# A change to a kernel

A Trainium2 kernel in raw Bass. Each change is traced through the code before it is run; then its result is given, and at the end why.

## The inputs

From the reference program:

~~~python
D_MODEL = 1024
BATCH = 1
SEQ = 512
DEPTH = 2
DEC_BATCH = 8
DEC_SEQ = 8
PAST_LEN = 4096
PAGE_SIZE = 128
D_MIX = D_MODEL
LRU_WIDTH = D_MIX // 4
LRU_BLOCKS = 4
LRU_BLOCK_W = LRU_WIDTH // LRU_BLOCKS
LRU_CONV_W = 4
LRU_C = 8.0
SC_WIDTH = D_MIX // 4
SC_CONV_W = 3
MLA_HEADS = 8
QK_NOPE = 64
QK_ROPE = 32
V_HEAD = (D_MIX - LRU_WIDTH - SC_WIDTH) // MLA_HEADS
Q_LORA = 256
KV_LORA = 128
ROPE_THETA = 10000.0
Q_BLOCK = 128
SM_SCALE = (QK_NOPE + QK_ROPE) ** -0.5
N_IN = 2 * LRU_WIDTH + 3 * SC_WIDTH + Q_LORA + KV_LORA + QK_ROPE
N_GROUPS = 4
EXPERTS_PER_GROUP = 4
N_EXPERTS = N_GROUPS * EXPERTS_PER_GROUP
TOP_K = 2
D_FF_EXPERT = D_MODEL // 4
ALPHA = (2 * DEPTH) ** 0.25
BETA = (8 * DEPTH) ** -0.25
LN_EPS = 1e-5
RMS_EPS = 1e-6
kernel_name = "hymba_rglru_sconv_mla_hmoe_step"
~~~

The reference program's inputs, by name, type and shape:

~~~text
x_prompt: float32 [1, 512, 1024]
x_sample: float32 [8, 8, 1024]
cache_ckv: float32 [2, 320, 128, 128]
cache_krope: float32 [2, 320, 128, 32]
state_lru_h: float32 [2, 8, 256]
state_lru_conv: float32 [2, 8, 3, 256]
state_sconv: float32 [2, 8, 2, 256]
page_table: int32 [8, 32]
w_in: float32 [2, 1024, 1696]
lru_conv_w: float32 [2, 4, 256]
lru_conv_b: float32 [2, 256]
lru_gate_x_w: float32 [2, 4, 64, 64]
lru_gate_x_b: float32 [2, 256]
lru_gate_a_w: float32 [2, 4, 64, 64]
lru_gate_a_b: float32 [2, 256]
lru_lambda: float32 [2, 256]
sc_conv_w: float32 [2, 3, 256]
q_norm_g: float32 [2, 256]
kv_norm_g: float32 [2, 128]
w_uq: float32 [2, 256, 768]
w_uk: float32 [2, 128, 8, 64]
w_uv: float32 [2, 128, 8, 64]
w_out: float32 [2, 1024, 1024]
ln_mix_g: float32 [2, 1024]
ln_mix_b: float32 [2, 1024]
router_group_w: float32 [2, 1024, 4]
router_group_b: float32 [2, 4]
router_expert_w: float32 [2, 1024, 16]
router_expert_b: float32 [2, 16]
w_gate: float32 [2, 16, 1024, 256]
w_up: float32 [2, 16, 1024, 256]
w_down: float32 [2, 16, 256, 1024]
ln_ffn_g: float32 [2, 1024]
ln_ffn_b: float32 [2, 1024]
~~~

## The kernel

This version passes the check below. Parts that the changes do not touch are left out, as marked.

~~~python
from contextlib import ExitStack
import numpy as np
import concourse.bass as bass
from concourse import mybir
F32 = mybir.dt.float32
I32 = mybir.dt.int32
ALU = mybir.AluOpType
ACT = mybir.ActivationFunctionType
AX = mybir.AxisListType.X
P = 128
D = 1024
DEPTH = 2
SEQ = 512
NB = 8
NS = 8
NTOK = SEQ + NB * NS
TILES = 5
HALF = NTOK // 2
KC = D // P
# ... lines 20 to 23 left out
PAST, PAGE = 4096, 128
# ... lines 25 to 28 left out
NE, FF = 16, 256
C = 128
SCALE = QK ** -0.5
ALPHA = (2 * DEPTH) ** 0.25
LN_EPS, RMS_EPS = 1e-5, 1e-6
MORE = (NTOK - 1) // C
ORDER = [0, 1, 2, 4, 3]
EARLY = 3
# ... lines 37 to 41 left out
LP = 604
# ... lines 43 to 50 stand in the diff
LOADS = [10, 9, 9, 9, 10, 10]
# ... lines 52 to 57 left out
def rows(t):
    return P if t < 4 else NTOK - SEQ
def cols(t):
    return slice(P * t, P * t + rows(t))
# ... lines 62 to 68 left out
class Own:
    def __init__(self, eng, sem, base=0):
        self.eng, self.sem, self.base, self.n = eng, sem, base, 0
    def __call__(self, ins):
        self.n += 1
        ins.then_inc(self.sem, 1)
    def settle(self):
        self.eng.wait_ge(self.sem, self.base + self.n)
    def link(self, ins):
        self(ins)
        self.settle()
def build(nc, a, o):
    ctx = ExitStack()
    with ctx:
# ... lines 83 to 94 stand in the diff
        scattered2 = ctx.enter_context(nc.semaphore("scattered2"))
        g_loaded = [ctx.enter_context(nc.semaphore(f"g_loaded{i}")) for i in range(4)]
        per_layer = {}
        def sem(name, signals):
            s = ctx.enter_context(nc.semaphore(name))
            per_layer[s.num] = signals
# ... lines 101 to 107 stand in the diff
        conv_ready, gate_made, gate_taken = sem("conv_ready", 2), sem("gate_made", 4), sem("gate_taken", 4)
# ... lines 109 to 121 left out
        idx_ready = sem("idx_ready", 1)
# ... lines 123 to 130 stand in the diff
        y_made, y_taken = sem("y_made", 5), sem("y_taken", 5)
# ... lines 132 to 141 stand in the diff
        ye_stored = [sem("ye_stored0", 16 * 8), sem("ye_stored1", 16 * 8)]
# ... lines 143 to 147 left out
        X = sb("X", [P, TILES, D])
# ... lines 149 to 154 left out
        KRT = sb("KRT", [ROPE, NTOK])
        wq_mem = sb("wq_mem", [P, 2 * D])
# ... lines 157 to 167 stand in the diff
        first_row = sb("first_row", [P, 1])
        idx_f = sb("idx_f", [P, NB * CHUNKS])
# ... lines 170 to 177 left out
        PS = ctx.enter_context(nc.psum_tensor("PS", [P, 8, 512], F32))
        xT = xt_mem[:, :].rearrange("p (c t) -> p c t", c=KC)
# ... lines 180 to 189 left out
        ln_rows = wq_mem[:, :].rearrange("p (a n) -> p a n", a=2)
        ident = const[:, C_ID:C_ID + P]
        tri = const[:, C_TRI:C_TRI + P]
        ones = const[:, C_ONE:C_ONE + P]
# ... lines 194 to 198 left out
        limits = const[:, C_LIM:C_LIM + MORE]
        pri = const[:, C_PRI:C_PRI + NE]
# ... lines 201 to 206 stand in the diff
            assert at[0] <= 17800, at[0]
            return arena[:, at[0] - n:at[0]]
        def v3(ap, k):
            return ap.rearrange("p (a b) -> p a b", a=k)
        PT = v3(take(TILES * 416), TILES)
# ... lines 212 to 244 left out
        xe_at = at[0]
        XE = v3(take(2 * D), 2)
        XET = take(2 * D).rearrange("p (b k n) -> p b k n", b=2, k=KC)
# ... lines 248 to 253 stand in the diff
        rt_at = [g_at]
# ... lines 255 to 260 left out
        GE, EL, EQ, POSF, DG = r5(4), r5(NE), r5(NE), r5(NE), r5(5)
        MM = r_take(3 * TILES * NE).rearrange("p (k t e) -> p k t e", k=3, t=TILES)
# ... lines 263 to 275 left out
        BN = sb("BN", [P, 2, 16])
        LSUM = sb("LSUM", [P, 4, NH])
        RL = sb("RL", [P, 4, NH])
        eps = sb("eps", [P, 3])
# ... lines 280 to 296 left out
        def lay(ap, l):
            sub = ap[bass.ds(l, 1)]
            names = "bcdef"[:len(ap.shape) - 1]
            return sub.rearrange(f"a {names[0]} {' '.join(names[1:])} -> (a {names[0]}) {' '.join(names[1:])}")
# ... lines 301 to 308 left out
        def load_params(eng, l):
            eng.dma_start(par[:, :, :], lay(a["par"], l)).then_inc(par_loaded, 16)
            eng.dma_start(gatew[:, :, :, :], lay(a["gatew"], l)).then_inc(par_loaded, 16)
            eng.dma_start(kvg[:, :], lay(a["kvg"], l).partition_broadcast(P)).then_inc(par_loaded, 16)
            eng.dma_start(w_ukT[:, :, :], lay(a["w_ukT"], l)).then_inc(par_loaded, 16)
# ... lines 314 to 326 stand in the diff
                sp.dma_start(slab(n % RING), lay(a["w_in"], l)[:, n, :]).then_inc(ring_loaded[n % RING], 16)
            for n in range(RING):
                w_in_load(0, n)
            for l in range(DEPTH):
                def w_out_load(n):
                    sp.dma_start(w_outs[n], lay(a["w_out"], l)[:, n, :]).then_inc((ring_loaded[5], wo_loaded, wo_loaded, ring_loaded[4])[n], 16)
# ... lines 333 to 341 left out
                sp.dma_start(slab(0), lay(a["w_in"], l)[:, 6, :]).then_inc(ring_loaded[0], 16)
                if l == 0:
                    sp.wait_ge(zero_ready, 1)
                    sp.dma_start(xs.rearrange("(p k) (j n) -> p (k j) n", p=P, n=256),
                                 zero[:, :].unsqueeze(1).to_broadcast([P, SLOTS // P * 4, 256])).then_inc(xs_zeroed, 16)
                    sp.dma_start(ys[NE * C:SLOTS, :].rearrange("(p k) (j n) -> p (k j) n", p=P, n=256),
                                 zero[:, :].unsqueeze(1).to_broadcast([P, OVER * C // P * 4, 256])).then_inc(xs_zeroed, 16)
                sp.wait_ge(norm_ready, count(l, norm_ready, TILES + 1))
                sp.dma_start(lay(o["ckv_p"], l).rearrange("b (t p) r -> p (b t) r", p=P), CKV[:, 0:4, :]).then_inc(out_stored, 16)
                sp.dma_start(lay(o["kr_p"], l).rearrange("b (t p) r -> p (b t) r", p=P), KR[:, 0:4, :]).then_inc(out_stored, 16)
                sp.dma_start(lay(o["ckv_s"], l).rearrange("b s r -> (b s) r"), CKV[0:64, 4, :]).then_inc(out_stored, 16)
                sp.dma_start(lay(o["kr_s"], l).rearrange("b s r -> (b s) r"), KR[0:64, 4, :]).then_inc(out_stored, 16)
# ... lines 354 to 359 left out
                    sp.dma_start(dst, ST2[at0:at0 + n, :]).then_inc(out_stored, 16)
# ... lines 361 to 366 stand in the diff
                for i in range(4):
# ... lines 368 to 376 left out
                sp.dma_start(ln_rows, lay(a["ln_mix"], l).partition_broadcast(P)).then_inc(ln_loaded, 16)
# ... lines 378 to 387 left out
                def xe_load(e, q):
                    sp.dma_start(XE[:, q, :], xs.rearrange("(e s) d -> e s d", s=C)[bass.ds(e, 1)].rearrange("e s d -> (e s) d")
                                 ).then_inc(xe_loaded[q], 16)
                def ye_store(e, q):
                    sp.wait_ge(ye_act, count(l, ye_act, e + 1))
                    sp.wait_ge(ye_dve, count(l, ye_dve, e + 1))
                    sp.sem_inc(held, 1)
                    sp.dma_start(ys.rearrange("(e s) d -> e s d", s=C)[bass.ds(e, 1)].rearrange("e s d -> (e s) d"),
                                 YE[:, q, :]).then_inc(ye_stored[q], 16)
                def moe_step(e, q, load_x=True, load_gu=True, load_dn=True):
                    if load_x:
                        sp.wait_ge(xet_made, count(l, xet_made, 2 * e + 2))
                        sp.sem_inc(held, 1)
                        xe_load(e + 2, q)
                    if load_gu:
                        sp.wait_ge(gu_made, count(l, gu_made, e + 1))
                        sp.sem_inc(held, 1)
                        for k in range(2):
                            expert_load(e + 2, 3 * q + k, k)
                    if load_dn:
                        sp.wait_ge(dn_made, count(l, dn_made, 2 * e))
                        sp.sem_inc(held, 1)
# ... lines 410 to 416 stand in the diff
# ... lines 417 to 424 left out
                sp.wait_ge(scattered2, l * (16 * 2 * EARLY) + 16 * 2 * EARLY)
                sp.sem_inc(held, 1)
# ... lines 427 to 522 left out
        def _(act):
            own = Own(act, act_own)
            for l in range(DEPTH):
# ... lines 526 to 555 left out
                act.activation(RST, SSQ, ACT.Sqrt, bias=eps[:, 0:1]).then_inc(rms_ready, 1)
# ... lines 557 to 559 left out
                def fm_copy(m):
                    act.wait_ge(fm_made, count(l, fm_made, m + 1))
                    j = m % 2
                    if m >= 6:
                        f = ACT.Gelu_apprx_tanh if m < 8 else ACT.Copy
                        act.activation(catT[:, m - 6, 0:HALF], PS[:, m % 2, 0:HALF], f)
                        act.activation(catT[:, m - 6, HALF:NTOK], PS[:, 2 + m % 2, 0:HALF], f).then_inc(fm_act, 1)
                    else:
                        act.activation(z_pad[:, j, 2:2 + HALF], PS[:, m % 2, 0:HALF], ACT.Copy)
                        act.activation(z_pad[:, j, 2 + HALF:2 + SEQ], PS[:, 2 + m % 2, 0:SEQ - HALF], ACT.Copy)
# ... lines 570 to 576 stand in the diff
# ... lines 577 to 674 left out
                for n in range(1, HALVES + 1):
                    for g in range(4):
                        ptd_copy(4 * (n - 1) + g)
                    if n == HALVES:
# ... lines 679 to 685 stand in the diff
                        o0_copy(n - 1)
                def norm(p):
                    r = rows(ORDER[p])
                    act.wait_ge(var_ready, count(l, var_ready, p + 1))
                    act.activation(BN[0:r, p % 2, 14:15], BN[0:r, p % 2, 13:14], ACT.Sqrt, bias=eps[0:r, 1:2]).then_inc(std_ready, 1)
                def x1_copy(p):
                    t = ORDER[p]
                    for half in range(2):
                        act.wait_ge(x1_made, count(l, x1_made, 2 * p + half + 1))
# ... lines 695 to 701 stand in the diff
                act.wait_ge(yc_made, count(l, yc_made, 1))
                act.activation(catT[0:64, 4:8, SEQ:NTOK], v3(PS[0:64, 5, 0:256], 4), ACT.Copy).then_inc(yc_act, 1)
# ... lines 704 to 707 left out
                x1_copy(2)
# ... lines 709 to 717 stand in the diff
                    act.wait_ge(xet_made, count(l, xet_made, 2 * e + 1))
                    act.activation(XET[:, q, 0:4, :], v3(PS[:, 0, :], 4), ACT.Copy).then_inc(xet_act, 1)
                def silu(e, q):
                    act.wait_ge(gu_made, count(l, gu_made, e + 1))
                    act.activation(SG[:, q, :], PS[:, 2 + q, 0:2 * C], ACT.Silu).then_inc(silu_ready, 1)
# ... lines 723 to 745 left out
                with act.If(n_over > 0):
                    with act.Fori(0, n_over) as i:
# ... lines 748 to 750 left out
                        act.activation(SG[:, 0, :], PS[:, 2, 0:2 * C], ACT.Silu).then_inc(ov_act[l], 1)
# ... lines 752 to 754 left out
            for t in range(TILES):
                act.wait_ge(var_ready, 2 * TILES * DEPTH - TILES + t + 1)
                act.activation(BN[0:rows(t), t % 2, 14:15], BN[0:rows(t), t % 2, 13:14], ACT.Sqrt, bias=eps[0:rows(t), 2:3]
# ... lines 758 to 775 stand in the diff
# ... lines 776 to 786 left out
                dve.sem_inc(ssq_ready, 1)
# ... lines 788 to 795 left out
# ... lines 796 to 802 stand in the diff
                    own(dve.tensor_scalar(PT[0:r, t, 0:QL], PT[0:r, t, 0:QL], RST[0:r, 2 * t:2 * t + 1], None, ALU.mult))
                    dve.scalar_tensor_tensor(out=CKV[0:r, t, :], in0=PT[0:r, t, QL:QL + R], scalar=RST[0:r, 2 * t + 1:2 * t + 2],
                                             in1=kvg[0:r, :], op0=ALU.mult, op1=ALU.mult).then_inc(norm_ready, 1)
                own.settle()
                dve.sem_inc(norm_ready, 1)
                dve.wait_ge(table_loaded, l * 16 + 16)
# ... lines 809 to 957 left out
                def max_d(n):
                    j, hf = n // 2, n % 2
# ... lines 960 to 966 stand in the diff
                    dve.wait_ge(dnm_ready, count(l, dnm_ready, 2 * j + 2))
                    dve.wait_ge(nmn_ready, count(l, nmn_ready, 1))
                    dve.tensor_reduce(NSD[:, j:j + 1], NM3[:, :, j], AX, ALU.min).then_inc(ns_ready, 1)
                def combine(j):
# ... lines 971 to 974 left out
                    own.link(dve.reciprocal(LD[:, j:j + 1], LD[:, j:j + 1]))
# ... lines 976 to 982 stand in the diff
# ... lines 983 to 1015 left out
                def stats(v, q):
                    bn = BN[0:v.shape[0], q, :]
# ... lines 1018 to 1020 left out
                def gain(n, v, t, q):
                    r = rows(t)
                    bn = BN[0:r, q, :]
# ... lines 1024 to 1026 left out
                    dve.scalar_tensor_tensor(out=X[0:r, t, :], in0=v, scalar=bn[:, 15:16], in1=ln_rows[0:r, 1, :], op0=ALU.mult, op1=ALU.add
                                             ).then_inc(x_ready, 1)
                def residual(p):
                    t = ORDER[p]
                    r = rows(t)
                    dve.wait_ge(y_made, count(l, y_made, p + 1))
                    if t == 4:
                        for q in range(2):
                            part = X[0:64, 4, 512 * q:512 * q + 512]
                            ins = dve.scalar_tensor_tensor(out=part, in0=part, scalar=ALPHA, in1=PS[64 * q:64 * q + 64, 2, :],
                                                           op0=ALU.mult, op1=ALU.add)
                    else:
                        b = 2 * (t % 2) if p < EARLY else 0
                        part = X[:, t, 256:D]
                        dve.wait_ge(y0_taken, count(l, y0_taken, 2))
                        ins = dve.scalar_tensor_tensor(out=part, in0=part, scalar=ALPHA, in1=PS[:, b:b + 2, :].rearrange("p a b -> p (a b)")[:, 256:D],
                                                       op0=ALU.mult, op1=ALU.add)
# ... lines 1044 to 1049 stand in the diff
                    residual(p)
                    t = ORDER[p]
                    gain(p + 1, X[0:rows(t), t, :], t, p % 2)
                norm_mix(0)
                norm_mix(1)
                dve.wait_ge(yc_made, count(l, yc_made, 1))
# ... lines 1056 to 1068 stand in the diff
                    own.link(dve.tensor_reduce(g_max, lg_g, AX, ALU.max))
                    own.link(dve.tensor_tensor(ge, lg_g, g_max.unsqueeze(2).to_broadcast([P, n, 4]), ALU.is_equal))
                    own.link(dve.tensor_tensor(ge, ge, each(pri[:, 0:4], n), ALU.mult))
                    own.link(dve.tensor_reduce(g_top, ge, AX, ALU.max))
                    own.link(dve.tensor_tensor(ge, ge, g_top.unsqueeze(2).to_broadcast([P, n, 4]), ALU.subtract))
                    own.link(dve.scalar_tensor_tensor(out=el.rearrange("p t (g e) -> p t g e", g=4), in0=ge.unsqueeze(3).to_broadcast([P, n, 4, 4]),
                                                      scalar=-NEG, in1=lg_e, op0=ALU.mult, op1=ALU.add))
                    for k, (m, top) in enumerate([(m1, t1), (m2, t2)]):
                        mm = MM[:, k, p0:p1, :]
                        own.link(dve.tensor_reduce(m, el, AX, ALU.max))
                        own.link(dve.tensor_tensor(eq, el, over16(m, n), ALU.is_equal))
                        own.link(dve.tensor_tensor(eq, eq, each(pri, n), ALU.mult))
                        own.link(dve.tensor_reduce(top, eq, AX, ALU.max))
                        own.link(dve.tensor_tensor(mm, eq, over16(top, n), ALU.is_equal))
                        if k == 0:
                            own.link(dve.scalar_tensor_tensor(out=el, in0=mm, scalar=NEG, in1=el, op0=ALU.mult, op1=ALU.add))
                    dve.tensor_tensor(MM[:, 2, p0:p1, :], MM[:, 0, p0:p1, :], MM[:, 1, p0:p1, :], ALU.add).then_inc(m_ready, 1)
                    own(dve.tensor_tensor(DG[:, p0:p1, 0:4], lg_g, g_max.unsqueeze(2).to_broadcast([P, n, 4]), ALU.subtract))
                    own(dve.tensor_tensor(DG[:, p0:p1, 4], m2, m1, ALU.subtract))
                def pick(dst, places, p0, p1):
                    n = p1 - p0
                    both = PICK[:, 0:2 * n * NE].rearrange("p (k t e) -> p k t e", k=2, t=n)
                    own.link(dve.tensor_tensor(both, MM[:, 0:2, p0:p1, :], places.unsqueeze(1).to_broadcast([P, 2, n, NE]), ALU.mult))
# ... lines 1092 to 1098 stand in the diff
                posf, eq = POSF[:, 0:EARLY, :], EQ[:, 0:EARLY, :]
                pos = v3(PS[:, 2, 0:EARLY * NE], EARLY)
                dve.wait_ge(pos_made, count(l, pos_made, 1))
                own(dve.tensor_tensor(posf, pos, each(first_slot, EARLY), ALU.add))
# ... lines 1103 to 1118 stand in the diff
                own.link(dve.scalar_tensor_tensor(out=OB, in0=INC[:, 0:NE], scalar=float(C), in1=gap, op0=ALU.mult, op1=ALU.add))
                own.link(dve.scalar_tensor_tensor(out=eq, in0=pos, scalar=float(C), in1=each(OB, n), op0=ALU.is_ge, op1=ALU.mult))
                own.link(dve.tensor_tensor(posf, posf, eq, ALU.add))
                pick(slot_i[:, :, EARLY:TILES], posf, EARLY, TILES).then_inc(slots_ready, 1)
                posf, eq = POSF[:, 0:EARLY, :], EQ[:, 0:EARLY, :]
# ... lines 1124 to 1200 left out
        def _(pe):
            pe.wait_ge(const_loaded, 16)
            pe.wait_ge(x_loaded, 32)
            for l in range(DEPTH):
                def turn_x(t):
                    r = rows(t)
                    if l > 0:
                        pe.wait_ge(x_ready, count(l, x_ready, t + 1 - TILES))
# ... lines 1209 to 1221 left out
                    narrow(t, slab(1), 256, 160).then_inc(tm_made, 1)
# ... lines 1223 to 1229 stand in the diff
                        for i in range(4):
                            ins = pe.transpose(PS[:, 4 + 2 * (p % 2) + half, P * i:P * i + r], X[0:r, t, 4 * half + i::KC], ident[0:r, 0:r])
                        ins.then_inc(x1_made, 1)
# ... lines 1233 to 1249 left out
                def project(m):
# ... lines 1251 to 1257 left out
                    for lo, n, bank in [(0, HALF, j), (HALF, HALF, 2 + j)]:
                        for c in range(KC):
                            ins = pe.matmul(PS[:, bank, 0:n], w[:, c, P * j:P * j + P], xT[:, c, lo:lo + n], start=(c == 0), stop=(c == KC - 1))
# ... lines 1261 to 1267 stand in the diff
                    for j in range(2):
# ... lines 1269 to 1277 left out
                for t in range(TILES):
# ... lines 1279 to 1284 left out
                    pe.transpose(PS[:, 6 + t % 2, 0:r], CKV[0:r, t, :], ident[0:r, 0:r])
# ... lines 1286 to 1292 stand in the diff
                for j in range(NH // 2):
# ... lines 1294 to 1413 left out
                def score_new():
                    pe.wait_ge(ot_taken, count(l, ot_taken, 4))
# ... lines 1416 to 1422 stand in the diff
                        pe.wait_ge(dpt_taken, count(l, dpt_taken, m - 1))
# ... lines 1424 to 1443 left out
                def turn_pn():
# ... lines 1445 to 1458 stand in the diff
# ... lines 1459 to 1497 left out
                def mix_out(p, quarters=range(1, 4)):
# ... lines 1499 to 1516 left out
# ... lines 1517 to 1525 stand in the diff
                    for p in places_:
                        t = ORDER[p]
                        ins = pe.transpose(PS[0:rows(t), 3, 32 * p:32 * p + 20], LGT[:, cols(t)], ident[0:20, 0:20])
                    ins.then_inc(rt_made, 1)
                def places(p0, p1, at_):
# ... lines 1531 to 1533 left out
                    for p in range(p0, p1 - 1):
                        r, m = rows(ORDER[p]), p1 - 1 - p
# ... lines 1536 to 1541 stand in the diff
# ... lines 1542 to 1546 left out
# ... lines 1547 to 1552 stand in the diff
                turn_l(0, range(EARLY))
                mix_out(4, [2])
                pe.wait_ge(m_ready, count(l, m_ready, 1))
                pe.wait_ge(y_taken, count(l, y_taken, 4))
                places(0, EARLY, 0).then_inc(pos_made, 1)
                mix_out(4, [3])
# ... lines 1559 to 1567 stand in the diff
                          start=False, stop=True, skip_group_check=True)
                counts = PS[:, 2, 128:128 + NE]
# ... lines 1570 to 1576 stand in the diff
                            ins = pe.transpose(PS[:, half, P * i:P * i + C], src[:, 4 * half + i::KC], ident)
                        if ins_sem is xet_made or half == 1:
# ... lines 1579 to 1586 left out
                def down(q, slot, ins_sem):
                    for n in range(2):
# ... lines 1589 to 1591 left out
# ... lines 1592 to 1601 stand in the diff
                        pe.wait_ge(ring_loaded[3 * q + k], loaded(l, 3 * q + k, eload(3 * q + k, i)))
                    pe.wait_ge(xet_act, count(l, xet_act, e + 1))
                    pe.wait_ge(xet_dve, count(l, xet_dve, e + 1))
# ... lines 1605 to 1607 left out
                def d_step(e, q, i):
                    pe.wait_ge(ring_loaded[3 * q + 2], loaded(l, 3 * q + 2, eload(3 * q + 2, i)))
                    pe.wait_ge(h_ready, count(l, h_ready, e + 1))
                    if not isinstance(e, int) or e >= 2:
# ... lines 1612 to 1623 stand in the diff
# ... lines 1624 to 1650 left out
def _constants():
# ... lines 1652 to 1660 left out
    pos = np.concatenate([np.arange(SEQ), PAST + np.arange(NB * NS) % NS, np.zeros(64)]).astype(np.float32)
    freqs = np.float32(10000.0) ** (-np.arange(16, dtype=np.float32) / np.float32(16))
    ang = pos[:, None] * freqs[None, :]
    both = np.concatenate([np.cos(ang), np.sin(ang)], 1).reshape(TILES, P, 32)
# ... lines 1665 to 1669 left out
    c[:, C_PRI:C_PRI + NE] = NE - e
# ... lines 1671 to 1676 stand in the diff
    from concourse.bass_utils import run_bass_kernel_spmd as _run
    g = {k: np.asarray(v) for k, v in inputs.items()}
    L = DEPTH
    arr = {"const": _constants(), "x_prompt": g["x_prompt"], "x_sample": g["x_sample"]}
# ... lines 1681 to 1689 left out
        arr[k] = g[k]
# ... lines 1691 to 1702 left out
    arr["par"] = np.concatenate(rows_, 1).reshape(L, NPAR, 2, P).transpose(0, 3, 2, 1)
# ... lines 1704 to 1710 stand in the diff
                                   g["cache_krope"].reshape(L * n_rows, KEYS_ROW, ROPE)], 2).reshape(L * n_rows, KROW)
# ... lines 1712 to 1723 left out
~~~

## The check

Each version is built for the chip and then run in the instruction-level simulator with its race detector on. The run must end, and the outputs must be finite and agree with the reference within bounds. A version can fail by a data race, a semaphore race, a deadlock, NaN or inf, wrong values, a read of memory that it has not written, or a refusal by the build. The simulator fills memory that was never written with NaN and refuses most reads of bytes that still belong to an earlier tile.

## Change 1, to the kernel above

~~~diff
--- before.py
+++ after.py
@@ -43,8 +43,8 @@
 P_CW, P_CB, P_GXB, P_GAB, P_LAM, P_SW, P_QG, P_H0, P_CS, P_SS = 0, 4, 5, 6, 7, 8, 11, 12, 20, 44
 NPAR = 60
 ST_H, ST_C, ST_S, NST = 0, 9, 36, 54
-C_ID, C_TRI, C_ONE, C_MASK, C_NEW, C_CS, C_SEL, C_P16, C_LIM, C_PRI, C_EC, C_GAP, C_IOTA, NCONST = np.cumsum(
-    [0, 128, 128, 128, 512, 256, 160, 8, 1, 4, 16, 16, 16, 16]).tolist()
+C_ID, C_TRI, C_ONE, C_MASK, C_NEW, C_CS, C_SEL, C_P16, C_LIM, C_PRI, C_EC, C_GAP, C_IOTA, C_ROW, NCONST = np.cumsum(
+    [0, 128, 128, 128, 512, 256, 160, 8, 1, 4, 16, 16, 16, 16, 128]).tolist()
 RING = 6
 SLAB = KC * W
 FIRST_E = 12
@@ -83,12 +83,11 @@
         def sb(name, shape, dt=F32):
             return ctx.enter_context(nc.sbuf_tensor(name, shape, dt))
         lasting = {}
-        for name in ["x_loaded", "table_loaded", "const_loaded", "xs_zeroed", "zero_ready", "dve_start",
-                     "dve_own", "act_own", "held"]:
+        for name in ["x_loaded", "table_loaded", "const_loaded", "xs_zeroed", "zero_ready", "dve_own", "act_own", "held"]:
             lasting[name] = ctx.enter_context(nc.semaphore(name))
         x_loaded, table_loaded, const_loaded = (lasting[n] for n in ["x_loaded", "table_loaded", "const_loaded"])
         xs_zeroed, zero_ready = (lasting[n] for n in ["xs_zeroed", "zero_ready"])
-        dve_start, dve_own, act_own, held = (lasting[n] for n in ["dve_start", "dve_own", "act_own", "held"])
+        dve_own, act_own, held = (lasting[n] for n in ["dve_own", "act_own", "held"])
         ring_loaded = [ctx.enter_context(nc.semaphore(f"ring_loaded{i}")) for i in range(RING)]
         kv_loaded = [ctx.enter_context(nc.semaphore(f"kv_loaded{i}")) for i in range(KVS)]
         scattered = ctx.enter_context(nc.semaphore("scattered"))
@@ -101,7 +100,7 @@
             return s
         def count(l, s, n):
             return l * per_layer[s.num] + n
-        par_loaded, uq_loaded, ln_loaded = sem("par_loaded", 16 * 7), sem("uq_loaded", 16 * 2), sem("ln_loaded", 16 * 2)
+        par_loaded, uq_loaded, ln_loaded = sem("par_loaded", 16 * 8), sem("uq_loaded", 16 * 2), sem("ln_loaded", 16 * 2)
         xt_made, xt_act = sem("xt_made", 10), sem("xt_act", 10)
         fm_made, fm_act, fm_dve = sem("fm_made", 10), sem("fm_act", 6), sem("fm_dve", 4)
         tm_made, tm_taken = sem("tm_made", 5), sem("tm_taken", 5)
@@ -123,8 +122,7 @@
         kt_ready, ds_made, dnm_ready, dp_ready = sem("kt_ready", 32), sem("ds_made", 8), sem("dnm_ready", 8), sem("dp_ready", 8)
         dpt_made, dpt_taken, dpv_made = sem("dpt_made", 32), sem("dpt_taken", 32), sem("dpv_made", 32)
         o0_taken, o1_taken, ns_ready, w3_ready = sem("o0_taken", 4), sem("o1_taken", 4), sem("ns_ready", 4), sem("w3_ready", 4)
-        sn_made, nmn_ready, pn_ready, ptn_made, ptn_taken, on_made = (
-            sem("sn_made", 1), sem("nmn_ready", 1), sem("pn_ready", 4), sem("ptn_made", 1), sem("ptn_taken", 1), sem("on_made", 1))
+        new_made, nmn_ready, pn_ready, ptn_taken = sem("new_made", 3), sem("nmn_ready", 1), sem("pn_ready", 4), sem("ptn_taken", 1)
         wo_loaded = sem("wo_loaded", 16 * 2)
         olt_made, olt_taken = sem("olt_made", 1), sem("olt_taken", 2)
         yc_made, yc_act, yc_dve = sem("yc_made", 1), sem("yc_act", 1), sem("yc_dve", 1)
@@ -132,10 +130,11 @@
         y0_made, y0_taken = sem("y0_made", 2), sem("y0_taken", 2)
         var_ready, std_ready, x_ready = sem("var_ready", 10), sem("std_ready", 10), sem("x_ready", 10)
         x1_made, x1_taken = sem("x1_made", 10), sem("x1_taken", 10)
-        lt_made, lt_taken = sem("lt_made", 2), sem("lt_taken", 2)
-        rt_made, lg_ready, re_ready = sem("rt_made", 2), sem("lg_ready", 1), sem("re_ready", 1)
+        lt_made, lt_taken = sem("lt_made", 1), sem("lt_taken", 1)
+        wg_ready, wg_made, oh_ready = sem("wg_ready", 1), sem("wg_made", 1), sem("oh_ready", 2)
+        rt_made, lg_ready, re_ready = sem("rt_made", 3), sem("lg_ready", 1), sem("re_ready", 1)
         m_ready, pos_made, early_ready, slots_ready = sem("m_ready", 2), sem("pos_made", 2), sem("early_ready", 1), sem("slots_ready", 2)
-        xe_loaded = [sem("xe_loaded0", 16 * 8), sem("xe_loaded1", 16 * 8)]
+        xe_loaded = [sem("xe_loaded0", 16 * 7), sem("xe_loaded1", 16 * 8)]
         xet_made, xet_act, xet_dve = sem("xet_made", 32), sem("xet_act", 16), sem("xet_dve", 16)
         gu_made, silu_ready, h_ready = sem("gu_made", 16), sem("silu_ready", 16), sem("h_ready", 16)
         dn_made, ye_act, ye_dve = sem("dn_made", 32), sem("ye_act", 16), sem("ye_dve", 16)
@@ -157,11 +156,12 @@
         gatew = sb("gatew", [P, 2, 2, P])
         w_ukT = sb("w_ukT", [NOPE, NH, R])
         w_uv = sb("w_uv", [P, NH * VH])
-        wr = sb("wr", [P, KC, 20])
+        wr = sb("wr", [P, KC, 22])
         par = sb("par", [P, 2, NPAR])
         kvg = sb("kvg", [P, R])
         rbias = sb("rbias", [20, 1])
-        const = sb("const", [P, NCONST])
+        rbias_row = sb("rbias_row", [P, 20])
+        const = sb("const", [P, C_ROW])
         zero = sb("zero", [P, 256])
         arena = sb("arena", [P, 17800])
         small = sb("small", [P, 64])
@@ -201,6 +201,7 @@
         first_slot = const[:, C_EC:C_EC + NE]
         gap = const[:, C_GAP:C_GAP + NE]
         iota = const[0:1, C_IOTA:C_IOTA + OVER]
+        slot_row = zero[:, 0:C]
         at = [0]
         def take(n):
             at[0] += n
@@ -248,6 +249,10 @@
         SG = v3(take(2 * 2 * C), 2)
         HT = take(2 * 2 * C).rearrange("p (b k n) -> p b k n", b=2, k=2)
         YE = v3(take(2 * D), 2)
+        OH = v3(arena[:, xe_at:xe_at + TILES * C], TILES)
+        WG = v3(arena[:, xe_at + 5 * D:xe_at + 5 * D + KC * 40], KC)
+        WGS = arena[:, xe_at + 5 * D + 320:xe_at + 5 * D + 360]
+        LG = v3(arena[:, xe_at + 5 * D + 360:xe_at + 5 * D + 400], 2)
         g_at = at[0]
         take(4 * D)
         G = [v3(arena[:, at_:at_ + 2 * D], 2) for at_ in (g_at, g_at + 2 * D, xe_at, xe_at + 2 * D)]
@@ -314,13 +319,14 @@
             eng.dma_start(w_uv[:, :], lay(a["w_uv"], l)).then_inc(par_loaded, 16)
             eng.dma_start(wr[:, :, :], lay(a["wr"], l)).then_inc(par_loaded, 16)
             eng.dma_start(rbias[:, :], lay(a["rbias"], l)).then_inc(par_loaded, 16)
+            eng.dma_start(rbias_row[:, :], lay(a["rbias"], l).rearrange("n a -> (a n)").partition_broadcast(P)).then_inc(par_loaded, 16)
         def load_queries(eng, l):
             eng.dma_start(w_uq, lay(a["w_uq"], l).rearrange("(k p) n -> p k n", p=P)).then_inc(uq_loaded, 16)
             eng.dma_start(w_uk, lay(a["w_uk"], l)).then_inc(uq_loaded, 16)
         block = ctx.enter_context(nc.Block())
         @block.sync
         def _(sp):
-            sp.dma_start(const[:, :], a["const"]).then_inc(const_loaded, 16)
+            sp.dma_start(const[:, :], a["const"][:, 0:C_ROW]).then_inc(const_loaded, 16)
             sp.dma_start(X[:, 0:4, :], a["x_prompt"].rearrange("a (t p) d -> p (a t) d", p=P)).then_inc(x_loaded, 16)
             sp.dma_start(X[0:64, 4, :], a["x_sample"].rearrange("b s d -> (b s) d")).then_inc(x_loaded, 16)
             def w_in_load(l, n):
@@ -361,6 +367,9 @@
                 sp.wait_ge(out_stored, count(l, out_stored, 16 * 10))
                 sp.sem_inc(states_stored, 1)
                 sp.wait_ge(fm_made, count(l, fm_made, 10))
+                if l == 0:
+                    sp.wait_ge(xs_zeroed, 32)
+                    sp.dma_start(slot_row, a["const"][:, C_ROW:C_ROW + C]).then_inc(const_loaded, 16)
                 w_out_load(0)
                 sp.wait_ge(idx_ready, count(l, idx_ready, 1))
                 sp.wait_ge(ql_taken, count(l, ql_taken, 1))
@@ -410,7 +419,6 @@
                         expert_load(e + 1, 3 * (1 - q) + 2, 2)
                     ye_store(e - 1, 1 - q)
                 sp.wait_ge(scattered, l * (16 * 2 * TILES) + 16 * 2 * TILES)
-                xe_load(0, 0)
                 xe_load(1, 1)
                 sp.wait_ge(xet_made, count(l, xet_made, 2))
                 xe_load(2, 0)
@@ -570,7 +578,7 @@
                         act.activation(seg_z(z_pad, j, 2, NS), v3(PS[:, 2 + m % 2, SEQ - HALF:HALF], NB), ACT.Copy).then_inc(fm_act, 1)
                 for m in range(2, 4):
                     fm_copy(m)
-                act.wait_ge(par_loaded, count(l, par_loaded, 16 * 7))
+                act.wait_ge(par_loaded, count(l, par_loaded, 16 * 8))
                 for g in range(2):
                     for j in range(2):
                         n = 2 * g + j
@@ -679,7 +687,7 @@
                         break
                     exp_d(n)
                     if n == 1:
-                        act.wait_ge(ptn_made, count(l, ptn_made, 1))
+                        act.wait_ge(new_made, count(l, new_made, 2))
                         act.activation(PTN, PS[0:64, 7, :], ACT.Copy).then_inc(ptn_taken, 1)
                     if n % 2 == 1:
                         weights(n // 2)
@@ -695,7 +703,7 @@
                         act.activation(xT[:, 4 * half:4 * half + 4, cols(t)], v3(PS[:, 4 + 2 * (p % 2) + half, :], 4)[:, :, 0:rows(t)], ACT.Copy
                                        ).then_inc(x1_taken, 1)
                 def lt_copy(n, lo, hi):
-                    act.wait_ge(par_loaded, count(l, par_loaded, 16 * 7))
+                    act.wait_ge(par_loaded, count(l, par_loaded, 16 * 8))
                     act.wait_ge(lt_made, count(l, lt_made, n + 1))
                     act.activation(LGT[:, lo:hi], PS[0:20, 6, 0:hi - lo], ACT.Identity, bias=rbias[:, 0:1]).then_inc(lt_taken, 1)
                 norm(0)
@@ -709,9 +717,8 @@
                 lt_copy(0, 0, EARLY * P)
                 norm(3)
                 x1_copy(3)
+                x1_copy(4)
                 norm(4)
-                x1_copy(4)
-                lt_copy(1, EARLY * P, NTOK)
                 act.wait_ge(lg_ready, count(l, lg_ready, 1))
                 act.activation(DG, DG, ACT.Exp).then_inc(re_ready, 1)
                 def xet_copy(e, q):
@@ -758,18 +765,18 @@
                                ).then_inc(std_ready, 1)
         @block.vector
         def _(dve):
-            dve.memset(PT[64:P, 4, :], 0.0).then_inc(dve_start, 1)
-            dve.memset(eps[:, 0:1], RMS_EPS).then_inc(dve_start, 1)
-            dve.memset(eps[:, 1:2], LN_EPS).then_inc(dve_start, 1)
-            dve.memset(eps[:, 2:3], LN_EPS / ALPHA ** 2).then_inc(dve_start, 1)
-            dve.memset(small[:, :], 1.0).then_inc(dve_start, 1)
-            dve.memset(first_row[:, :], 0.0).then_inc(dve_start, 1)
-            dve.wait_ge(dve_start, 6)
+            own = Own(dve, dve_own)
+            own(dve.memset(PT[64:P, 4, :], 0.0))
+            own(dve.memset(eps[:, 0:1], RMS_EPS))
+            own(dve.memset(eps[:, 1:2], LN_EPS))
+            own(dve.memset(eps[:, 2:3], LN_EPS / ALPHA ** 2))
+            own(dve.memset(small[:, :], 1.0))
+            own(dve.memset(first_row[:, :], 0.0))
+            own.settle()
             dve.wait_ge(const_loaded, 16)
             layer_rows = float(a["cache"].shape[0] // DEPTH)
-            own = Own(dve, dve_own)
             for l in range(DEPTH):
-                dve.wait_ge(par_loaded, count(l, par_loaded, 16 * 7))
+                dve.wait_ge(par_loaded, count(l, par_loaded, 16 * 8))
                 own(dve.memset(xa_pad[:, :, 0:3], 0.0))
                 own(dve.memset(z_pad[:, :, 0:2], 0.0))
                 for j in range(2):
@@ -796,7 +803,7 @@
                 own(dve.tensor_tensor(KR[:, :, 0:16], r4[0], r4[1], ALU.subtract))
                 own.link(dve.tensor_tensor(KR[:, :, 16:32], r4[2], r4[3], ALU.add))
                 dve.wait_ge(rms_ready, count(l, rms_ready, 1))
-                dve.wait_ge(par_loaded, count(l, par_loaded, 16 * 7))
+                dve.wait_ge(par_loaded, count(l, par_loaded, 16 * 8))
                 own.link(dve.reciprocal(RST, RST))
                 for t in range(TILES):
                     r = rows(t)
@@ -960,7 +967,7 @@
                     dve.wait_ge(ds_made, count(l, ds_made, n + 1))
                     dve.tensor_reduce(NM3[:, hf, j:j + 1], PS[:, 0:4, :], mybir.AxisListType.XY, ALU.max, negate=True).then_inc(dnm_ready, 1)
                 def max_new():
-                    dve.wait_ge(sn_made, count(l, sn_made, 1))
+                    dve.wait_ge(new_made, count(l, new_made, 1))
                     own.link(dve.tensor_tensor(PN[:, :], PS[:, 7, 0:PAIRS * 64], mask_new, ALU.add))
                     dve.tensor_reduce(NM3[:, 2, :], v3(PN[:, :], PAIRS), AX, ALU.max, negate=True).then_inc(nmn_ready, 1)
                 def smallest(j):
@@ -976,7 +983,7 @@
                     own.link(dve.tensor_scalar(w, w, LD[:, j:j + 1], None, ALU.mult))
                     dve.wait_ge(o0_taken, count(l, o0_taken, j + 1))
                     own.link(dve.tensor_scalar(ol, O0, W3[:, 0, j:j + 1], None, ALU.mult))
-                    dve.wait_ge(on_made, count(l, on_made, 1))
+                    dve.wait_ge(new_made, count(l, new_made, 3))
                     own.link(dve.scalar_tensor_tensor(out=ol, in0=PS[:, 7, R * j:R * j + R], scalar=W3[:, 2, j:j + 1], in1=ol,
                                                       op0=ALU.mult, op1=ALU.add))
                     dve.wait_ge(dpv_made, count(l, dpv_made, 4 * (2 * j + 2)))
@@ -1044,6 +1051,10 @@
                     ins.then_inc(y_taken, 1)
                     dve.wait_ge(y_taken, count(l, y_taken, p + 1))
                     stats(X[0:r, t, :], p % 2)
+                for k in range(2):
+                    own(dve.tensor_tensor(WG[:, :, 20 * k:20 * k + 20], wr[:, :, 0:20], wr[:, :, 20 + k:21 + k].to_broadcast([P, KC, 20]), ALU.mult))
+                own.settle()
+                dve.sem_inc(wg_ready, 1)
                 dve.wait_ge(ln_loaded, count(l, ln_loaded, 16))
                 own(dve.memset(OT[:, 0:1], 0.0))
                 def norm_mix(p):
@@ -1056,13 +1067,15 @@
                 dve.tensor_copy(catT[64:P, 4:8, SEQ:NTOK], v3(PS[0:64, 6, 0:256], 4)).then_inc(yc_dve, 1)
                 norm_mix(2)
                 norm_mix(3)
+                dve.wait_ge(wg_made, count(l, wg_made, 1))
+                own(dve.tensor_copy(WGS[:, 0:20], PS[:, 3, 160:180]))
+                own(dve.tensor_tensor(WGS[:, 20:40], PS[:, 3, 180:200], rbias_row[:, :], ALU.add))
                 def over16(ap, n):
                     return ap.unsqueeze(2).to_broadcast([P, n, NE])
                 def each(ap, n):
                     return ap.unsqueeze(1).to_broadcast([P, n, ap.shape[1]])
-                def route(p0, p1):
+                def route(p0, p1, lg):
                     n = p1 - p0
-                    lg = v3(PS[:, 3, 32 * p0:32 * p1], n)
                     lg_g, lg_e = lg[:, :, 0:4], lg[:, :, 4:20].rearrange("p t (g e) -> p t g e", g=4)
                     ge, el, eq = GE[:, p0:p1, :], EL[:, p0:p1, :], EQ[:, p0:p1, :]
                     g_max, g_top, m1, t1, m2, t2 = (SC[:, k, p0:p1] for k in range(6))
@@ -1092,7 +1105,7 @@
                     own.link(dve.tensor_reduce(SL[:, :, p0:p1], both, AX, ALU.add))
                     return dve.tensor_copy(dst, SL[:, :, p0:p1])
                 dve.wait_ge(rt_made, count(l, rt_made, 1))
-                route(0, EARLY)
+                route(0, EARLY, v3(PS[:, 3, 0:32 * EARLY], EARLY))
                 dve.wait_ge(m_ready, count(l, m_ready, 1))
                 own.link(dve.tensor_tensor(CUM, MM[:, 2, 0, :], MM[:, 2, 1, :], ALU.add))
                 own(dve.tensor_tensor(CUM, CUM, MM[:, 2, 2, :], ALU.add))
@@ -1103,16 +1116,38 @@
                 own.link(dve.tensor_scalar(GEA, pos, float(C), None, ALU.is_ge))
                 own.link(dve.scalar_tensor_tensor(out=eq, in0=GEA, scalar=1e6, in1=posf, op0=ALU.mult, op1=ALU.add))
                 pick(slot_a[:, :, :], eq, 0, EARLY).then_inc(early_ready, 1)
-                norm_mix(4)
+                dve.wait_ge(const_loaded, 32)
+                def one_hot(p):
+                    return dve.tensor_scalar(OH[:, p, :], slot_row, POSF[:, p, 0:1], MM[:, 2, p, 0:1], ALU.is_equal, ALU.mult)
+                own(one_hot(0))
+                own(one_hot(1))
+                own(one_hot(2))
+                own.settle()
+                dve.sem_inc(oh_ready, 1)
+                residual(4)
+                raw, bn = X[:, 3, :], BN[:, 0, :]
+                dve.wait_ge(std_ready, count(l, std_ready, TILES))
+                own.link(dve.reciprocal(bn[:, 15:16], bn[:, 14:15]))
+                own.link(dve.tensor_scalar(bn[:, 0:1], bn[:, 12:13], bn[:, 15:16], -1.0, ALU.mult, ALU.mult))
+                own(dve.scalar_tensor_tensor(out=LG[:, 1, :], in0=WGS[:, 0:20], scalar=bn[:, 0:1], in1=WGS[:, 20:40], op0=ALU.mult, op1=ALU.add))
+                dve.wait_ge(x1_made, count(l, x1_made, 10))
+                own(dve.scalar_tensor_tensor(out=raw, in0=raw, scalar=bn[:, 12:13], in1=ln_rows[:, 0, :], op0=ALU.subtract, op1=ALU.mult))
                 dve.wait_ge(rt_made, count(l, rt_made, 2))
-                route(EARLY, TILES)
+                own(dve.tensor_tensor(LG[:, 0, :], PS[:, 3, 96:116], rbias_row[:, :], ALU.add))
+                dve.wait_ge(rt_made, count(l, rt_made, 3))
+                own.link(dve.scalar_tensor_tensor(out=LG[:, 1, :], in0=PS[:, 3, 128:148], scalar=bn[:, 15:16], in1=LG[:, 1, :], op0=ALU.mult, op1=ALU.add))
+                route(EARLY, TILES, LG)
+                dve.scalar_tensor_tensor(out=raw, in0=raw, scalar=bn[:, 15:16], in1=ln_rows[:, 1, :], op0=ALU.mult, op1=ALU.add
+                                         ).then_inc(x_ready, 1)
                 own.settle()
                 dve.sem_inc(lg_ready, 1)
                 n = TILES - EARLY
                 posf, eq = POSF[:, EARLY:TILES, :], EQ[:, EARLY:TILES, :]
                 pos = v3(PS[:, 2, 64:64 + n * NE], n)
                 dve.wait_ge(pos_made, count(l, pos_made, 2))
-                own(dve.tensor_tensor(posf, pos, each(first_slot, n), ALU.add))
+                own.link(dve.tensor_tensor(posf, pos, each(first_slot, n), ALU.add))
+                own(one_hot(3))
+                one_hot(4).then_inc(oh_ready, 1)
                 own.link(dve.tensor_tensor(OTC, PS[:, 2, 128:128 + NE].unsqueeze(2).to_broadcast([P, NE, MORE]), each(limits, NE), ALU.is_gt))
                 own.link(dve.tensor_reduce(OT[:, 1:NE + 1], OTC, AX, ALU.add))
                 own.link(dve.tensor_tensor_scan(INC, ones[:, 0:NE + 1], OT, 0.0, ALU.mult, ALU.add))
@@ -1223,7 +1258,10 @@
                 def turn_x1(p):
                     t = ORDER[p]
                     r = rows(t)
-                    pe.wait_ge(x_ready, count(l, x_ready, p + 1))
+                    if p < TILES - 1:
+                        pe.wait_ge(x_ready, count(l, x_ready, p + 1))
+                    else:
+                        pe.wait_ge(y_taken, count(l, y_taken, TILES))
                     if p >= 2:
                         pe.wait_ge(x1_taken, count(l, x1_taken, 2 * p - 2))
                     for half in range(2):
@@ -1261,7 +1299,7 @@
                     ins.then_inc(fm_made, 1)
                 for m in range(4):
                     project(m)
-                pe.wait_ge(par_loaded, count(l, par_loaded, 16 * 7))
+                pe.wait_ge(par_loaded, count(l, par_loaded, 16 * 8))
                 pe.wait_ge(conv_ready, count(l, conv_ready, 2))
                 pe.wait_ge(tm_taken, count(l, tm_taken, TILES))
                 for g in range(2):
@@ -1286,7 +1324,7 @@
                     pe.transpose(PS[0:ROPE, 6 + t % 2, P:P + r], KR[0:r, t, :], ident[0:r, 0:r]).then_inc(kt_made, 1)
                 for m in range(6, 8):
                     project(m)
-                pe.wait_ge(par_loaded, count(l, par_loaded, 16 * 7))
+                pe.wait_ge(par_loaded, count(l, par_loaded, 16 * 8))
                 pe.wait_ge(uq_loaded, count(l, uq_loaded, 16 * 2))
                 pe.wait_ge(ckt_ready, count(l, ckt_ready, TILES))
                 pe.wait_ge(cqt_ready, count(l, cqt_ready, TILES))
@@ -1416,7 +1454,7 @@
                     for j in range(PAIRS):
                         pe.matmul(PS[:, 7, 64 * j:64 * j + 64], QLd[:, P * j:P * j + P], CKT[:, SEQ:NTOK], start=True, stop=False)
                         ins = pe.matmul(PS[:, 7, 64 * j:64 * j + 64], QRr[0:ROPE, P * j:P * j + P], KRT[:, SEQ:NTOK], start=False, stop=True)
-                    ins.then_inc(sn_made, 1)
+                    ins.then_inc(new_made, 1)
                 def turn_pd(m):
                     pe.wait_ge(dp_ready, count(l, dp_ready, m // 4 + 1))
                     if m >= 2:
@@ -1445,14 +1483,14 @@
                     pe.wait_ge(pn_ready, count(l, pn_ready, PAIRS))
                     for j in range(PAIRS):
                         ins = pe.transpose(PS[0:64, 7, P * j:P * j + P], PN[:, 64 * j:64 * j + 64], ident)
-                    ins.then_inc(ptn_made, 1)
+                    ins.then_inc(new_made, 1)
                 def weigh_new():
                     pe.wait_ge(ptn_taken, count(l, ptn_taken, 1))
                     for j in range(PAIRS):
                         for c in range(2):
                             ins = pe.matmul(PS[64 * c:64 * c + 64, 7, R * j:R * j + R], PTN[:, P * j + 64 * c:P * j + 64 * c + 64], CKV[0:64, 4, :],
                                             start=True, stop=True)
-                    ins.then_inc(on_made, 1)
+                    ins.then_inc(new_made, 1)
                 pe.wait_ge(qr_ready, count(l, qr_ready, 1))
                 pe.wait_ge(ql_taken, count(l, ql_taken, 1))
                 pe.wait_ge(q4_loaded, count(l, q4_loaded, 16 * 19))
@@ -1517,9 +1555,9 @@
                     if n == 3:
                         ins.then_inc(y_made, 1)
                 def logits(n, lo, hi):
-                    pe.wait_ge(par_loaded, count(l, par_loaded, 16 * 7))
+                    pe.wait_ge(par_loaded, count(l, par_loaded, 16 * 8))
                     for c in range(KC):
-                        ins = pe.matmul(PS[0:20, 6, 0:hi - lo], wr[:, c, :], xT[:, c, lo:hi], start=(c == 0), stop=(c == KC - 1))
+                        ins = pe.matmul(PS[0:20, 6, 0:hi - lo], wr[:, c, 0:20], xT[:, c, lo:hi], start=(c == 0), stop=(c == KC - 1))
                     ins.then_inc(lt_made, 1)
                 def turn_l(n, places_):
                     pe.wait_ge(lt_taken, count(l, lt_taken, n + 1))
@@ -1536,6 +1574,22 @@
                         ins = pe.matmul(v3(out[:, (p + 1 - p0) * NE:], m), ones[0:r, :], MM[0:r, 2, p, :].unsqueeze(1).to_broadcast([r, m, NE]),
                                         start=False, stop=True, skip_group_check=True)
                     return ins
+                def weigh_gains():
+                    pe.wait_ge(wg_ready, count(l, wg_ready, 1))
+                    for c in range(KC):
+                        ins = pe.matmul(PS[:, 3, 160:200], ones, WG[:, c, :], start=(c == 0), stop=(c == KC - 1))
+                    ins.then_inc(wg_made, 1)
+                def late_logits(p):
+                    t = ORDER[p]
+                    pe.wait_ge(x1_taken, count(l, x1_taken, 2 * p + 2))
+                    for c in range(KC):
+                        ins = pe.matmul(PS[0:rows(t), 3, 32 * p:32 * p + 20], xT[:, c, cols(t)], wr[:, c, 0:20], start=(c == 0), stop=(c == KC - 1))
+                    ins.then_inc(rt_made, 1)
+                def dispatch(half, i, p, start, stop):
+                    t = ORDER[p]
+                    r = rows(t)
+                    return pe.matmul(PS[:, half, P * i:P * i + C], X[0:r, t, 4 * half + i::KC], OH[0:r, p, :], start=start, stop=stop,
+                                     skip_group_check=True)
                 mix_out(0)
                 turn_ol()
                 mix_out(1)
@@ -1547,6 +1601,7 @@
                 turn_x1(1)
                 mix_out(3)
                 turn_x1(2)
+                weigh_gains()
                 pe.wait_ge(x1_taken, count(l, x1_taken, 2 * EARLY))
                 logits(0, 0, EARLY * P)
                 mix_out(4, [1])
@@ -1559,9 +1614,13 @@
                 turn_x1(3)
                 turn_x1(4)
                 pe.wait_ge(early_ready, count(l, early_ready, 1))
-                pe.wait_ge(x1_taken, count(l, x1_taken, 10))
-                logits(1, EARLY * P, NTOK)
-                turn_l(1, range(EARLY, TILES))
+                late_logits(3)
+                late_logits(4)
+                pe.wait_ge(oh_ready, count(l, oh_ready, 1))
+                for half in range(2):
+                    for i in range(4):
+                        for p in range(EARLY):
+                            dispatch(half, i, p, p == 0, p == EARLY - 1)
                 pe.wait_ge(m_ready, count(l, m_ready, 2))
                 places(EARLY, TILES, 64)
                 pe.matmul(PS[:, 2, 64:64 + 2 * NE].rearrange("p (t e) -> p t e", t=2), ones, CUM.unsqueeze(1).to_broadcast([P, 2, NE]),
@@ -1570,7 +1629,14 @@
                 pe.matmul(counts, ones, CUM, start=True, stop=False)
                 pe.matmul(counts, ones[0:64, :], MM[0:64, 2, 3, :], start=False, stop=False)
                 pe.matmul(counts, ones, MM[:, 2, 4, :], start=False, stop=True).then_inc(pos_made, 1)
-                pe.wait_ge(slots_ready, count(l, slots_ready, 2))
+                pe.wait_ge(oh_ready, count(l, oh_ready, 2))
+                pe.wait_ge(x_ready, count(l, x_ready, TILES))
+                for half in range(2):
+                    for i in range(4):
+                        dispatch(half, i, 3, False, False)
+                        ins = dispatch(half, i, 4, False, True)
+                    ins.then_inc(xet_made, 1)
+                pe.wait_ge(slots_ready, count(l, slots_ready, 1))
                 def turn_e(src, ins_sem):
                     for half in range(2):
                         for i in range(4):
@@ -1592,10 +1658,9 @@
                         if ins_sem is dn_made or n == 1:
                             ins.then_inc(ins_sem, 1)
                 def t_step(e, q, i):
-                    pe.wait_ge(xe_loaded[q], count(l, xe_loaded[q], i * 16 + 16))
-                    if not isinstance(e, int) or e > 0:
-                        pe.wait_ge(xet_act, count(l, xet_act, e))
-                        pe.wait_ge(xet_dve, count(l, xet_dve, e))
+                    pe.wait_ge(xe_loaded[q], count(l, xe_loaded[q], i * 16 + 16 * q))
+                    pe.wait_ge(xet_act, count(l, xet_act, e))
+                    pe.wait_ge(xet_dve, count(l, xet_dve, e))
                     turn_e(XE[:, q, :], xet_made)
                 def g_step(e, q, i):
                     for k in range(2):
@@ -1612,12 +1677,12 @@
                         pe.wait_ge(ye_act, count(l, ye_act, e - 1))
                         pe.wait_ge(ye_dve, count(l, ye_dve, e - 1))
                     down(q, 3 * q + 2, dn_made)
-                t_step(0, 0, 0)
                 g_step(0, 0, 0)
+                pe.wait_ge(slots_ready, count(l, slots_ready, 2))
+                d_step(0, 0, 0)
                 t_step(1, 1, 0)
                 g_step(1, 1, 0)
                 t_step(2, 0, 1)
-                d_step(0, 0, 0)
                 g_step(2, 0, 1)
                 t_step(3, 1, 1)
                 d_step(1, 1, 0)
@@ -1671,6 +1736,7 @@
     c[:, C_EC:C_EC + NE] = e * C
     c[:, C_GAP:C_GAP + NE] = (NE - 1) * C - e * C
     c[:, C_IOTA:C_IOTA + NE] = e
+    c[:, C_ROW:C_ROW + C] = np.arange(C)
     return c
 def kernel(**inputs):
     import concourse.bacc as _bacc
@@ -1704,7 +1770,8 @@
     arr["kvg"] = g["kv_norm_g"][:, None]
     arr["ln_mix"] = np.stack([g["ln_mix_g"], g["ln_mix_b"]], 1)
     arr["ln_ffn"] = np.stack([g["ln_ffn_g"], g["ln_ffn_b"]], 1)
-    arr["wr"] = np.concatenate([g["router_group_w"], g["router_expert_w"]], 2).reshape(L, P, KC, 20)
+    arr["wr"] = np.concatenate([g["router_group_w"], g["router_expert_w"], g["ln_mix_g"][:, :, None], g["ln_mix_b"][:, :, None]],
+                               2).reshape(L, P, KC, 22)
     arr["rbias"] = np.concatenate([g["router_group_b"], g["router_expert_b"]], 1)[:, :, None]
     n_rows = g["cache_ckv"].shape[1] * ROWS_PAGE
     arr["cache"] = np.concatenate([g["cache_ckv"].reshape(L * n_rows, KEYS_ROW, R),
~~~

### Trace

1. Hunks in order.
- Constants: `C_ROW` added, 15 names for 15 numbers.
- Semaphores: `dve_start` becomes `own`; `par_loaded` is 16*8; `sn_made`, `ptn_made`, `on_made` become `new_made` (3). `lt_made`/`lt_taken` are 1, `rt_made` 3, `wg_*` and `oh_ready` new, `xe_loaded[0]` 16*7.
- SBUF: `wr` 22 wide, `rbias_row`, `slot_row` over `zero`; `OH`, `WG`, `WGS`, `LG` in the arena.
- SP: the `slot_row` load, `xe_load(0, 0)` removed; in `load_params`: the `rbias_row` load.
- ACT: new counts; `x1_copy(4)` before `norm(4)`; second `lt_copy` removed.
- DVE: `WG`, `WGS`, `one_hot`, split `norm_mix(4)`, `route` over `LG`.
- PE: `weigh_gains` and `late_logits` in bank 3, `dispatch` in banks 0 and 1, `t_step(0,0,0)` removed.
- Host: 22 columns in `wr`, arange in `const`.

2. Is the constant table right? The sum before `C_ROW` is 384+512+256+160+8+1+4+64 = 1389, and NCONST is 1517. The SBUF tile holds 1389 columns and its load takes 0:1389. The row load takes the last 128. This closes.

3. Does `slot_row` overwrite `zero` too soon, or confuse waits on `const_loaded`? SP waits `xs_zeroed` at 32, both zero DMAs landed, and `fm_made` at 10, which PE gives after its own wait for 16 and after DVE's `conv_ready`. DVE waits for 32 before `one_hot`. The printed lines close it.

4. Do semaphore totals balance? `par_loaded` has seven old loads plus one, 128. `new_made` is raised by scores, transposes and weights in PE order, waited at 1, 2, 3; each later raise depends on ACT or DVE having passed the previous wait (`pn_ready`, `ptn_taken`). `rt_made` gets one from `turn_l(0)` and two from `late_logits`. `xet_made` gets two from the late dispatch in place of expert 0's. `xe_loaded[0]` loses one load, and `t_step(2,0,1)` waits for i*16 + 0 = 16, while q = 1 at i = 0 waits for 16. All agree.

5. Can the new tail deadlock? DVE: three `one_hot`, `residual(4)` raising `y_taken` to 5, then `std_ready` 5. PE: `turn_x1(4)` waits `y_taken` 5. ACT: `x1_copy(4)` after that, then `norm(4)`. `stats` follows `y_taken` on DVE without PE. No cycle appears. The raw write into X tile 3 waits `x1_made` 10, so PE's transposes have read it.

6. Arena overlap. From `xe_at`: XE 0..2047, XET 2048..4095, SG and HT 4096..5119, YE 5120..7167. OH takes 0..639, inside XE[0]; `xe_load(1, 1)` starts at 1024; `xe_load(2, 0)` waits `xet_made` 2, after every dispatch. WG, WGS and LG take 5120..5519 inside YE, whose first write follows expert 0's down product. Names left out of print may alias here; the printed ones do not collide.

7. Operands. `one_hot` uses two fp32 `[P, 1]` scalars, legal on VectorE. Expert 0 has first slot 0, so POSF column 0 against 0..127 is the right key. `rbias_row` and `wr[:, :, 20:22]` are loaded before use under `par_loaded`. `dispatch` gives features on partitions and slots in columns, the XET layout.

8. Bank 3: does `weigh_gains` meet an old reader? Tile 1's y lies in banks 2 and 3. `turn_x1(1)` waits `x_ready` 2, after `residual(1)`; `turn_x1(2)` follows. The write at 160:200 is ordered after that read.

9. What orders the next PE write of bank 3 against DVE's reads of `PS[:, 3, 160:180]` and `PS[:, 3, 180:200]`? DVE runs `norm_mix(3)`, waits `wg_made` 1, then reads. PE runs `weigh_gains`, `logits(0, ...)`, `mix_out(4, [1])`, then `turn_l(0, range(EARLY))`. The only wait in `turn_l` is `lt_taken` 1, raised by ACT's `lt_copy(0, 0, EARLY * P)`, which stands before `norm(3)`. DVE reaches its two reads only after `norm(3)` has given `std_ready` 4. So ACT's signal cannot come from after the reads, and nothing printed makes PE await the two `WGS` instructions. The hidden `mix_out` body would have to wait on a DVE value later than `norm_mix(3)`; its banks 0 and 1 need only `residual(2)`. PE transposes into columns 0:20, 32:52 and 64:84 while DVE reads columns 160:200, the same bank and quadrants. The Trainium skill's PSUM page says different bytes of one bank and quadrant still collide, and asks for a guard by bank.

10. A second place of that kind? `late_logits(3)` raises `rt_made` to 2, and DVE reads `PS[:, 3, 96:116]`. PE goes on to `late_logits(4)` at columns 128:148, waiting only `x1_taken` 10 from ACT. DVE first performs the full-width raw subtraction after `x1_made` 10, so the write and read can coincide. For contrast, `early_ready` still keeps `route(0, EARLY)`'s reads away from these writes. No such wait exists for these two pairs.

11. Does the split accumulation in `dispatch` hold its sums? In bank 0, i = 0 runs p = 0 with start, then p = 1, 2, setting bits for columns 0:128. Then i = 1 starts, and the PSUM page of the Trainium skill says a starting matmul clears the bits of the whole 2 KiB bank in the written quadrants. After i = 3 only 384:512 have bits set. Later `dispatch(half, 0, 3, False, False)` finds clear bits and overwrites 0:128; tile 3 then adds. The same happens for i = 1 and i = 2; i = 3 alone adds. Early tokens of expert 0 lose six of eight feature chunks in banks 0 and 1. That gives finite wrong values under whole-bank clearing, on every schedule. `skip_group_check=True` silences only the group check.

12. Do dispatch writes collide with `residual(4)` in banks 0 and 1? `turn_x1(4)` has awaited `y_taken` 5 before them. Closed.

13. Weighing: two faults stand. The missing order on bank 3 is met in layer 0 at `turn_l(0)`, before dispatch and before any comparison of outputs, and the absence of a wait holds on every schedule. The cleared bits would show only in the final values. The forecast is a race report on bank 3, with wrong values next if the detector does not treat disjoint columns as a conflict.

Verdict before the run: it fails with a data race (chance of passing: 9 in 100).

### Result

The version failed with a data race.

~~~text
PsumBankConflict: PSUM bank conflict (core 0): DVE READ(PS) and the earlier PE WRITE(PS) both use PSUM bank 3, partitions 0-31, and nothing orders them: the earlier instruction is PE instruction #1521 and engine DVE is only synchronized with PE instructions through #1510.
Prior Instruction I-6203 :  PE Matmult out=[dt.float32@PS_set+1600:[[4096, 128], [1, 20]]] in=[dt.float32@const_set:[[1389, 20], [1, 20]], dt.float32@arena_set+4864:[[17800, 20], [1, 128]]] start_tensor_calc=True stop_tensor_calc=True is_transpose=True tile_size=(32, 128) tile_position=(0, 0)  update:S[rt_made]++1
Current Instruction I-2873 : DVE TensorCopy wait:S[wg_made]>=1 out=[dt.float32@arena_set+7488:[[17800, 128], [1, 20]]] in=[dt.float32@PS_set+1696:[[4096, 128], [1, 20]]]  update:S[dve_own]++1
Prior Instruction Traceback:
  File 
~~~

## Trying a fix

Step 9 found it. DVE's TensorCopy I-2873 reads `WGS` input at PS+1696, bank 3 column 160; PE's #1521 (I-6203), the last transpose of `turn_l`, writes PS+1600, column 64. `lt_taken` comes from ACT before `norm(3)`, so PE needs a DVE signal.

~~~diff
--- before.py
+++ after.py
@@ -132,5 +132,5 @@
         x1_made, x1_taken = sem("x1_made", 10), sem("x1_taken", 10)
         lt_made, lt_taken = sem("lt_made", 1), sem("lt_taken", 1)
-        wg_ready, wg_made, oh_ready = sem("wg_ready", 1), sem("wg_made", 1), sem("oh_ready", 2)
+        wg_ready, wg_made, oh_ready = sem("wg_ready", 2), sem("wg_made", 1), sem("oh_ready", 2)
         rt_made, lg_ready, re_ready = sem("rt_made", 3), sem("lg_ready", 1), sem("re_ready", 1)
         m_ready, pos_made, early_ready, slots_ready = sem("m_ready", 2), sem("pos_made", 2), sem("early_ready", 1), sem("slots_ready", 2)
@@ -1070,5 +1070,6 @@
                 dve.wait_ge(wg_made, count(l, wg_made, 1))
                 own(dve.tensor_copy(WGS[:, 0:20], PS[:, 3, 160:180]))
-                own(dve.tensor_tensor(WGS[:, 20:40], PS[:, 3, 180:200], rbias_row[:, :], ALU.add))
+                own.link(dve.tensor_tensor(WGS[:, 20:40], PS[:, 3, 180:200], rbias_row[:, :], ALU.add))
+                dve.sem_inc(wg_ready, 1)
                 def over16(ap, n):
                     return ap.unsqueeze(2).to_broadcast([P, n, NE])
@@ -1133,7 +1134,6 @@
                 dve.wait_ge(x1_made, count(l, x1_made, 10))
                 own(dve.scalar_tensor_tensor(out=raw, in0=raw, scalar=bn[:, 12:13], in1=ln_rows[:, 0, :], op0=ALU.subtract, op1=ALU.mult))
-                dve.wait_ge(rt_made, count(l, rt_made, 2))
-                own(dve.tensor_tensor(LG[:, 0, :], PS[:, 3, 96:116], rbias_row[:, :], ALU.add))
                 dve.wait_ge(rt_made, count(l, rt_made, 3))
+                own.link(dve.tensor_tensor(LG[:, 0, :], PS[:, 3, 96:116], rbias_row[:, :], ALU.add))
                 own.link(dve.scalar_tensor_tensor(out=LG[:, 1, :], in0=PS[:, 3, 128:148], scalar=bn[:, 15:16], in1=LG[:, 1, :], op0=ALU.mult, op1=ALU.add))
                 route(EARLY, TILES, LG)
@@ -1562,4 +1562,5 @@
                 def turn_l(n, places_):
                     pe.wait_ge(lt_taken, count(l, lt_taken, n + 1))
+                    pe.wait_ge(wg_ready, count(l, wg_ready, 2))
                     for p in places_:
                         t = ORDER[p]
@@ -1584,5 +1585,6 @@
                     pe.wait_ge(x1_taken, count(l, x1_taken, 2 * p + 2))
                     for c in range(KC):
-                        ins = pe.matmul(PS[0:rows(t), 3, 32 * p:32 * p + 20], xT[:, c, cols(t)], wr[:, c, 0:20], start=(c == 0), stop=(c == KC - 1))
+                        w = wr[:, c, 0:20] if p < TILES - 1 else WG[:, c, 0:20]
+                        ins = pe.matmul(PS[0:rows(t), 3, 32 * p:32 * p + 20], xT[:, c, cols(t)], w, start=(c == 0), stop=(c == KC - 1))
                     ins.then_inc(rt_made, 1)
                 def dispatch(half, i, p, start, stop):
@@ -1621,5 +1623,5 @@
                     for i in range(4):
                         for p in range(EARLY):
-                            dispatch(half, i, p, p == 0, p == EARLY - 1)
+                            dispatch(half, i, p, i == 0 and p == 0, p == EARLY - 1)
                 pe.wait_ge(m_ready, count(l, m_ready, 2))
                 places(EARLY, TILES, 64)
~~~

A second `wg_ready` holds `turn_l` until both `WGS` reads end, with no cycle and no new semaphore. Waiting for `rt_made` 3 cures step 10's pair, one start per bank cures step 11, `own.link` settles `LG[:, 1, :]` before its reuse, and `WG` gives the raw tile's logits their gain. The remaining risk is in left-out lines: aliases in the arena, bank 2 after `slots_ready` 1, and the order around the earlier `d_step(0, 0, 0)`. Chance of passing: 72 in 100.

The patched version passed the check.

The run confirms the patched set as a whole, in the simulator and not on a chip; no hunk was tested alone. The bank 3 fault is cured: `turn_l` now waits until both `WGS` reads have ended. Overlaps are given up: PE's transposes, and `mix_out(4, [2])` behind them, with `norm_mix(3)`, and DVE's `LG[:, 0, :]` read with `late_logits(4)`. There a single `rt_made` raise after the second product would also serve.

## Why change 1 failed

The Trainium skill's PSUM page judges two engines by bank and 32-partition quadrant, so disjoint columns give no protection. Before the change DVE had no `WGS` reads in bank 3. Its router reads came after the last transpose of `turn_l`, and PE's next writes there waited for DVE's later signals.

A chip would be harmed where the accesses overlap: the PSUM page gives error status 1004 and wrong data for a colliding read.

The trace in hindsight. The forecast was right. Step 9 decided it, finding the exact pair; it leaned on the unprinted `mix_out` body, and the message settles that doubt.

Step 6 is incomplete: `G[2]` also starts at `xe_at` and covers OH's 640 columns, and the waits that separate them are not printed. The patched version keeps this layout, and its run shows no collision there.

Step 13, "two faults stand", is false. Step 10's second bank 3 race and step 11's cleared bits already join step 9's. Two slips were missed. `late_logits(4)` multiplies raw X by `wr`, though the DVE formula needs the gain-scaled `WG`. DVE also reads `LG[:, 1, :]` back with no settle after the `own` that wrote it.

The patched version mends all of these: a wait for `rt_made` 3 before either logits read, start only at `i == 0 and p == 0`, `WG` for the last tile, and `own.link` on `LG[:, 0, :]`. Their separate effects in the failing version were not run.

To carry over. When a PE product is parked in spare columns of a PSUM bank, find the wait that holds PE's next write to the same quadrants of that bank until the other engine's read is done, and check that its signal comes after the read. When a matmul is moved to data before its normalisation, check that its weights carry the gain.
